# A change to a kernel

A Trainium2 kernel in Tile for eight cores. Each change is traced through the code before it is run; then its result is given, and at the end why.

## The inputs

From the reference program:

~~~python
D_MODEL = 1024
BATCH = 1
SEQ = 1024
DEPTH = 1
MIX_WIDTH = D_MODEL
C_CONV = MIX_WIDTH // 2
CONV_HEADS = 8
C_POOL = MIX_WIDTH - C_CONV
POOL_WINDOWS = (2, 4, 8, 16)
N_POOL_GROUPS = len(POOL_WINDOWS)
POOL_GROUP = C_POOL // N_POOL_GROUPS
CONV_K = 31
D_FF = ((8 * D_MODEL // 3 + 255) // 256) * 256
D_PLE = 256
EPS = 1e-6
kernel_name = "hybrid_conformer_conv_multiscale_pool_block"
_drawn_inputs = setup_float32
def setup_float32(seed: int = 0) -> dict:
    key = jax.random.key(0)
    ks = jax.random.split(key, 20)
    L, D = DEPTH, D_MODEL
    n = lambda k, shape, fan: jax.random.normal(k, shape, jnp.float32) * (fan ** -0.5)
    gain = lambda k, shape: 1.0 + 0.05 * jax.random.normal(k, shape, jnp.float32)
    return {
        "x": jax.random.normal(ks[0], (BATCH, SEQ, D), jnp.float32),
        "p": jax.random.normal(ks[1], (DEPTH, BATCH, SEQ, D_PLE), jnp.float32),
        "g_mix": gain(ks[2], (L, D)),
        "w_in": n(ks[3], (L, D, 2 * C_CONV + C_POOL), D),
        "conv_w": n(ks[4], (L, CONV_K, C_CONV), CONV_K),
        "conv_b": 0.02 * jax.random.normal(ks[5], (L, C_CONV), jnp.float32),
        "ln_g": gain(ks[6], (L, C_CONV)),
        "ln_b": 0.02 * jax.random.normal(ks[7], (L, C_CONV), jnp.float32),
        "pool_w": n(ks[8], (L, N_POOL_GROUPS, POOL_GROUP, POOL_GROUP), POOL_GROUP),
        "pool_scale": gain(ks[9], (L, C_POOL)),
        "w_out": n(ks[10], (L, MIX_WIDTH, D), MIX_WIDTH),
        "g_ffn": gain(ks[11], (L, D)),
        "w_gate_up": n(ks[12], (L, D, 2 * D_FF), D),
        "w_down": n(ks[13], (L, D_FF, D), D_FF),
        "g_ple_gate": gain(ks[14], (L, D)),
        "w_ple_gate": n(ks[15], (L, D, D), D),
        "w_ple_up": n(ks[16], (L, D_PLE, D), D_PLE),
        "g_ple_post": gain(ks[17], (L, D)),
        "g_final": gain(ks[18], (D,)),
    }
def setup_float32(seed=0):
    import zlib
    import numpy as np
    out = dict(_drawn_inputs(seed))
    spreads = {}
    factors = {'conv_b': 3.937, 'ln_b': 8.0, 'g_ple_gate': 8.0, 'g_ple_post': 3.139}
    for name, (base, spread) in spreads.items():
        noise = np.random.default_rng([zlib.crc32(name.encode()), seed]).standard_normal(out[name].shape)
        drawn = base * np.exp(spread * noise) if base else spread * noise
        out[name] = __import__('jax').numpy.asarray(drawn.astype(out[name].dtype))
    for name, factor in factors.items():
        out[name] = (out[name] * factor).astype(out[name].dtype)
    return out
def setup_inputs():
    return {k: jnp.asarray(v).astype(jnp.bfloat16) for k, v in setup_float32(0).items()}
~~~

## The kernel

This version passes the check below.

~~~python
import numpy as np
from concourse import mybir, bass
from concourse.libnrt import PhysicalAddress, get_dma_mask_from_physical, logical_to_physical_core_id
from concourse.masks import make_identity
AF = mybir.ActivationFunctionType
OP = mybir.AluOpType
BF = mybir.dt.bfloat16
F32 = mybir.dt.float32
EPS = 1e-6
FF = 1408
NP = 11
OWN_FIRST = 3
HU = 32
HV = 16
def input_shard_spec():
    return {
        "p": (None, None, ("core_a", "core_b", "hbm"), None),
        "w_down": (None, "hbm", None),
    }
def _count_fix():
    c = np.zeros((8, 128, 64), np.float32)
    t = np.arange(16)
    for r in range(8):
        for g, w in enumerate((2, 4, 8, 16)):
            c[r, :, 16 * g:16 * (g + 1)] = (w / np.minimum(128 * r + t + 1, w))[None, :]
    return c
def _halo_mask():
    m = np.ones((8, 32, 1), np.float32)
    m[0] = 0.0
    return m
def kernel(tc, ins, outs):
    nc = tc.nc
    V, S, G, T = nc.vector, nc.scalar, nc.gpsimd, nc.tensor
    out = outs[0]
    x = ins["x"]
    mtab = nc.inline_tensor(_halo_mask(), name="mtab")
    ctab = nc.inline_tensor(_count_fix(), name="ctab")
    sync_info = mybir.DependencyInfo(mybir.DependencyClass.Sync, mybir.DependencyReason.DATA)
    ET = mybir.EngineType
    with tc.sbuf_pool(name="sb", bufs=1) as sb, \
            tc.tile_pool(name="ps", bufs=8, space=bass.MemoryType.PSUM) as pp, \
            tc.manual_schedule(engines={ET.PE, ET.DVE, ET.Activation, ET.Pool, ET.SP}):
        def bank(name, shape=(128, 512), dt=F32):
            return pp.tile(list(shape), dt, name=name, tag="bank")
        def st(shape, dt, name, **kw):
            return sb.tile(list(shape), dt, name=name, **kw)
        def load(o, i, eng=None):
            return (eng or nc.sync).dma_start(out=o, in_=i)
        def rows(ap):
            return ap.rearrange("(k p) f -> p k f", p=128)
        def mm(o, l, r, start, stop):
            T.matmul(o, l, r, start=start, stop=stop, skip_group_check=True)
        def addr(core):
            phys = logical_to_physical_core_id(core, 0, trn_type="TRN2")
            return phys, PhysicalAddress.from_phys(phys)
        def send(i, target, pairs):
            for arm in tc.SwitchCoreId([ET.Pool], n=128):
                r = arm.logical % 8
                to = target(r)
                if to is None:
                    continue
                me, _ = addr(arm.logical)
                phys, pa = addr(arm.logical - r + to)
                mask = 0xffff if phys // 2 == me // 2 else get_dma_mask_from_physical(me, phys)
                for dst, src in pairs:
                    cc.remote_dma(dst(r), src, remote_sem=cc.sems[i if isinstance(i, int) else i(r)], pid=pa.pnc, routing_id=pa.rid,
                                  dma_engine_mask=mask, local_sem=cc.sems[S_L])
                    sent[arm.logical] = sent.get(arm.logical, 0) + bin(mask).count("1")
        def incs(src_rank, dst_rank):
            return 16 if src_rank // 4 == dst_rank // 4 else 8
        xg = st((128, 2, 8, 128), BF, "xg")
        R2 = st((128, 2, 128), F32, "R2")
        recv = st((128, 1024), BF, "recv")
        fin = st((128, 2, 8, 512), BF, "fin")
        fr4 = st((128, 8), F32, "fr4")
        coll = tc.collective(replica_groups=[list(range(8))],
                             shared_outs=[xg[:], R2[:], recv[:], fin[:], fr4[:]], sems=11)
        cc = coll.__enter__()
        S_X, S_R, S_D, S_F, S_L = 0, 1, 2, 2, 10
        sent = {}
        wab = [st((128, 2, 8, 256), BF, f"wab{i}", tag="w12", bufs=4) for i in range(2)]
        def load_ab(i, ba, c, eng=None):
            load(wab[i][:, ba, 4 * c:4 * c + 4, :], rows(ins["w_in"][0, 512 * c:512 * c + 512, 512 * ba + 256 * i:512 * ba + 256 * i + 256]), eng)
        load_ab(0, 1, 0, S)
        gmr = st((8, 128), BF, "gmr")
        load(gmr[:], ins["g_mix"][0].rearrange("(k p) -> k p", p=128), S)
        sa = st((124, 128), BF, "sa")
        load(sa[:], ins["conv_w"][0].rearrange("j (c p) -> (j c) p", p=128), S)
        S.preload_act_table(AF.Silu)
        wz = st((128, 512), BF, "wz")
        V.memset(wz[:], 0.0)
        ident = st((128, 128), BF, "ident")
        make_identity(nc, ident[:])
        nh = st((128, 2), F32, "nh")
        G.memset(nh[:], -0.5)
        wc2 = st((128, 2, 16, 4, 2), BF, "wc2")
        G.memset(wc2[:, :, 15, :, :], 0.0)
        W = HU + 128
        ux = st((128, 4, W), BF, "ux")
        uy = st((128, 4, W), BF, "uy")
        G.memset(ux[:, :, W - 1:W], 0.0)
        G.memset(uy[:, :, W - 1:W], 0.0)
        onesf = st((128, 128), F32, "onesf")
        V.memset(onesf[:], 1.0)
        ones1 = st((1, 128), BF, "ones1")
        V.memset(ones1[:], 1.0)
        onesc = st((128, 1), BF, "onesc")
        V.memset(onesc[:], 1.0)
        hident = st((128, 128), BF, "hident")
        V.tensor_scalar(hident[:], ident[:], 0.5, None, OP.mult)
        hid2 = st((128, 64), BF, "hid2")
        V.tensor_tensor(hid2[:], hident[:, 0:64], hident[:, 64:128], OP.add)
        ssx = st((128, 2), F32, "ssx")
        V.memset(ssx[:], 1.0)
        warm = bank("warm")
        pgm = bank("pgm", (128, 8), BF)
        psw = bank("psw", (128, 124), BF)
        for i in range(7):
            mm(warm[:], wz[:, 0:128], wz[:], True, True)
            if i == 4:
                T.transpose(pgm[:], gmr[:], ident[0:8, 0:8])
                T.transpose(psw[:], sa[:], ident[0:124, 0:124])
            if i == 2:
                pid = nc.partition_id()
        hb = pid % 2
        xr = st((128, 1024), BF, "xr")
        load(xr[:], x[0, bass.ds(pid * 128, 128), :])
        xh = st((HU, 1024), BF, "xh")
        load(xh[:], x[0, bass.ds((pid * 128 + 1024 - HU) % 1024, HU), :])
        wvv = st((128, 8, 512), BF, "wvv", tag="wv8")
        load_ab(0, 1, 1)
        load_ab(0, 0, 0)
        mask = st((HU, 1), F32, "mask")
        load(mask[:], mtab[bass.ds(pid, 1), :, :].rearrange("o p c -> (o p) c"))
        load_ab(0, 0, 1)
        for ba in (1, 0):
            for c in range(2):
                load_ab(1, ba, c)
        convb = st((1, 512), BF, "convb")
        load(convb[:], ins["conv_b"][:, :])
        for c in range(2):
            load(wvv[:, 4 * c:4 * c + 4, :], rows(ins["w_in"][0, 512 * c:512 * c + 512, 1024:1536]))
        poolw = st((128, 4, 128), BF, "poolw")
        load(poolw[:], ins["pool_w"][0].rearrange("g c d -> c g d"))
        psb = st((128, 512), BF, "psb")
        load(psb[:], ins["pool_scale"][:, :].broadcast_to([128, 512]))
        sv = st((24, 128), BF, "sv")
        load(sv[0:4, :], ins["ln_g"][0].rearrange("(k p) -> k p", p=128))
        load(sv[4:8, :], ins["ln_b"][0].rearrange("(k p) -> k p", p=128))
        load(sv[8:16, :], ins["g_ffn"][0].rearrange("(k p) -> k p", p=128))
        load(sv[16:24, :], ins["g_ple_gate"][0].rearrange("(k p) -> k p", p=128))
        cons = st((128, 4, 16), F32, "cons")
        load(cons[:], ctab[bass.ds(pid, 1), :, :].rearrange("o p (g t) -> (o p) g t", g=4))
        wout = st((128, 8, 1024), BF, "wout", tag="wo")
        for c in (1, 0):
            load(wout[:, 4 * c:4 * c + 4, :], rows(ins["w_out"][0, 512 * c:512 * c + 512, :]))
        def rsq(dst, src, scale, f=1.0, n=1):
            tmp = st((128, n), F32, f"rq_{dst.name}")
            V.tensor_scalar(tmp[:], src, scale / (f * f), EPS / (f * f), OP.mult, OP.add)
            G.tensor_tensor(dst[:], tmp[:], nh[:, 0:n], OP.pow)
        gm = st((128, 8), F32, "gm")
        V.tensor_copy(gm[:], pgm[:])
        lo, hi = slice(0, 64), slice(64, 128)
        for h, own, oth in ((0, lo, hi), (1, hi, lo)):
            pw_ = psw[own, :].rearrange("p (j c) -> p j c", c=4)
            V.tensor_copy(wc2[own, h, :, :, :], pw_[:, 0:31:2, :, None].broadcast_to([64, 16, 4, 2]))
            S.activation(wc2[oth, h, 0:15, :, :], pw_[:, 1:30:2, :, None].broadcast_to([64, 15, 4, 2]), AF.Copy)
        W = HU + 128
        hT = st((128, 8, W), BF, "hT")
        junk = st((128, 1024), BF, "junk")
        S.activation(junk[:], xr[:], AF.Square, accum_out=ssx[:, 0:1])
        pt = [bank(f"pt{q}", (128, 4, W), BF) for q in range(2)]
        for k in range(8):
            T.transpose(pt[k // 4][:, k % 4, HU:], xr[:, 128 * k:128 * k + 128], ident[:])
        for k in range(8):
            T.transpose(pt[k // 4][:, k % 4, 0:HU], xh[:, 128 * k:128 * k + 128], ident[0:HU, 0:HU])
        junkh = st((HU, 1024), BF, "junkh")
        V.scalar_tensor_tensor(junkh[:], xh[:], 1.0, xh[:], OP.mult, OP.mult, accum_out=ssx[0:HU, 1:2])
        r1 = st((128, 2), F32, "r1")
        rsq(r1, ssx[:], 1.0 / 1024, n=2)
        for k in range(4):
            V.tensor_scalar(hT[:, k, :], pt[0][:, k, :], gm[:, k:k + 1], None, OP.mult)
        for k in range(4, 8):
            S.activation(hT[:, k, :], pt[1][:, k - 4, :], AF.Copy, scale=gm[:, k:k + 1])
        diag = st((128, 4, 2, 16, 64), BF, "diag", tag="dg")
        wv = wc2[:].rearrange("p h m c o -> p c h m o")
        hi2 = hid2[:].rearrange("p (m o) -> p m o", o=2)
        def dg(e, c, h):
            e.tensor_tensor(diag[:, c, h].rearrange("p j (m o) -> p j m o", o=2),
                            hi2[:, None, :, :].broadcast_to([128, 16, 32, 2]),
                            wv[:, c, h, :, None, :].broadcast_to([128, 16, 32, 2]), OP.mult)
        dg1 = st((128, 128), F32, "dg1")
        dgh = st((HU, HU), F32, "dgh")
        V.tensor_scalar(dg1[:], ident[:], r1[:, 0:1], None, OP.mult)
        V.tensor_scalar(dgh[:], ident[0:HU, 0:HU], r1[0:HU, 1:2], mask[:, 0:1], OP.mult, OP.mult)
        for c in (1, 2, 3):
            dg(G, c, 1)
        dg(V, 0, 0)
        pb = [bank(f"pb{i}", (128, 2, W)) for i in range(2)]
        pa = [bank(f"pa{i}", (128, 2, W)) for i in range(2)]
        pR1 = bank("pR1", (128, W))
        R1 = st((128, W), F32, "R1")
        def ab_mms(i, ba):
            p = (pa, pb)[ba][i]
            for k in range(8):
                for m in range(2):
                    mm(p[:, m, :], wab[i][:, ba, k, 128 * m:128 * m + 128], hT[:, k, :], k == 0 and m == 0, k == 7)
        ab_mms(0, 1)
        mm(pR1[:, HU:], onesf[:], dg1[:], True, True)
        mm(pR1[:, 0:HU], onesf[0:HU, :], dgh[:], False, True)
        S.activation(R1[:], pR1[:], AF.Copy)
        ab_mms(0, 0)
        ab_mms(1, 1)
        ab_mms(1, 0)
        E = HV + 128
        v = st((128, 4, E), BF, "v")
        tb = st((128, 4, W), BF, "tb")
        ar = st((128, 4, W), BF, "ar")
        R1b = R1[:, None, :].broadcast_to([128, 2, W])
        def u_tb(i):
            sl = slice(2 * i, 2 * i + 2)
            V.tensor_tensor(tb[:, sl, :], pb[i][:], R1b, OP.mult)
            S.activation(tb[:, sl, :], tb[:, sl, :], AF.Tanh, scale=0.5)
        def u_out(i, mid):
            sl = slice(2 * i, 2 * i + 2)
            V.tensor_tensor(ar[:, sl, :], pa[i][:], R1b, OP.mult)
            mid()
            for own, oth, t in ((slice(0, 64), slice(64, 128), ux), (slice(64, 128), slice(0, 64), uy)):
                V.scalar_tensor_tensor(t[own, sl, :], tb[own, sl, :], 1.0, ar[own, sl, :], OP.add, OP.mult)
                S.activation(t[oth, sl, 0:W - 1], t[own, sl, 1:W], AF.Copy)
        u_tb(0)
        dg(V, 0, 1)
        u_out(0, lambda: None)
        u_tb(1)
        dg(V, 1, 0)
        u_out(1, lambda: dg(V, 2, 0))
        dg(V, 3, 0)
        pv = [bank(f"pv{i}", (128, 2, E)) for i in range(2)]
        def v_mms(k0, k1):
            for k in range(k0, k1):
                for m in range(4):
                    mm(pv[m // 2][:, m % 2, :], wvv[:, k, 128 * m:128 * m + 128], hT[:, k, HU - HV:], k == 0 and m % 2 == 0, k == 7)
        py = [bank(f"py{i}", (128, 256)) for i in range(2)]
        bst = st((128, 2, 6), F32, "bst")
        mixT = st((128, 8, 128), BF, "mixT")
        def conv(c):
            p = py[c // 2]
            if c % 2 == 0:
                mm(p[:], ones1[:], convb[:, 128 * c:128 * c + 256], True, False)
            for h, t in ((0, ux), (1, uy)):
                o = 128 * (c % 2) + 64 * h
                for m in range(16):
                    mm(p[:, o:o + 64], t[:, c, 2 * m + 2:2 * m + 130], diag[:, c, h, m, :], False, m == 15)
        pw = st((128, 4, 128), BF, "pw")
        V.tensor_tensor(pw[:], poolw[:], psb[:].rearrange("p (g d) -> p g d", g=4), OP.mult)
        conv(0)
        v_mms(0, 4)
        conv(1)
        v_mms(4, 8)
        for i in range(2):
            V.tensor_tensor(v[:, 2 * i:2 * i + 2, :], pv[i][:], R1[:, None, HU - HV:].broadcast_to([128, 2, E]), OP.mult)
        V.bn_stats(bst[:, 0, :], py[0][:])
        s2 = st((128, 4, E), BF, "s2")
        s4 = st((128, 3, E), BF, "s4")
        V.tensor_tensor(s2[:, :, 1:E], v[:, :, 1:E], v[:, :, 0:E - 1], OP.add)
        V.tensor_tensor(s4[:, :, 3:E], s2[:, 1:4, 3:E], s2[:, 1:4, 1:E - 2], OP.add)
        chunks = [(0, 3), (3, 6), (6, 9), (9, 11)]
        wgu = []
        def load_gu(ci):
            a, b = chunks[ci]
            w = (b - a) * 128
            wgu.append(st((128, 2, 8, w), BF, f"wgu{a}", tag="w12", bufs=4))
            return [load(wgu[ci][:, s], rows(ins["w_gate_up"][0, :, bass.ds(hb * FF + (s * 2816 + a * 128), w)])) for s in range(2)]
        load_gu(0)
        load_gu(1)
        conv(2)
        psv = bank("psv", (128, 24), BF)
        T.transpose(psv[:], sv[:], ident[0:24, 0:24])
        cols = st((128, 24), F32, "cols")
        S.activation(cols[:], psv[:], AF.Copy)
        conv(3)
        V.bn_stats(bst[:, 1, :], py[1][:])
        pq = bank("pq", (128, 4, 128))
        pq2 = bank("pq2", (128, 4, 128))
        for g in range(4):
            mm(pq2[:, g, :], pw[:, g, :], v[:, g, HV:], g == 0, True)
        vq = st((128, 4, 128), F32, "vq")
        S.activation(vq[:], pq2[:], AF.Copy)
        first = True
        for g, srcs in ((0, [s2[:, 0, HV:]]), (1, [s4[:, 0, HV:]]),
                        (2, [s4[:, 1, HV - 4 * i:E - 4 * i] for i in range(2)]),
                        (3, [s4[:, 2, HV - 4 * i:E - 4 * i] for i in range(4)])):
            for i, s in enumerate(srcs):
                mm(pq[:, g, :], pw[:, g, :], s, first, i == len(srcs) - 1)
                first = False
        mv = st((128, 2), F32, "mv")
        V.bn_aggr(mv[:], bst[:])
        rl = st((128, 1), F32, "rl")
        rsq(rl, mv[:, 1:2], 1.0)
        V.tensor_tensor(pq[:, :, 0:16], pq[:, :, 0:16], cons[:], OP.mult)
        for g, w in enumerate((2, 4, 8, 16)):
            V.scalar_tensor_tensor(mixT[:, 4 + g, :], pq[:, g, :], 1.0 / w, vq[:, g, :], OP.mult, OP.subtract)
        LG, LB, GF, GP = 0, 4, 8, 16
        po = [bank(f"po{i}", (128, 2, 128)) for i in range(4)]
        for m in range(8):
            mm(po[m // 2][:, m % 2, :], xr[:, 128 * m:128 * m + 128], ident[:], m % 2 == 0, False)
        yn = st((128, 512), BF, "yn")
        za = st((128, 2, 128), BF, "za")
        pyt = [bank(f"pyt{i}", (128, 2, 128), BF) for i in range(2)]
        def q_part(k):
            for m in range(8):
                mm(po[m // 2][:, m % 2, :], wout[:, k, 128 * m:128 * m + 128], mixT[:, k, :], False, False)
        def yn_t(i):
            V.tensor_scalar(yn[:, 256 * i:256 * i + 256], py[i][:], mv[:, 0:1], rl[:, 0:1], OP.subtract, OP.mult)
            for c in range(2):
                T.transpose(pyt[i][:, c, :], yn[:, 256 * i + 128 * c:256 * i + 128 * c + 128], ident[:])
        for k in range(4, 7):
            q_part(k)
        yn_t(0)
        q_part(7)
        yn_t(1)
        for c in range(2):
            S.activation(mixT[:, c, :], pyt[0][:, c, :], AF.Silu, scale=cols[:, LG + c:LG + c + 1], bias=cols[:, LB + c:LB + c + 1])
        for c in range(2):
            V.tensor_scalar(za[:, c, :], pyt[1][:, c, :], cols[:, LG + 2 + c:LG + 3 + c], cols[:, LB + 2 + c:LB + 3 + c], OP.mult, OP.add)
        S.activation(mixT[:, 2:4, :], za[:], AF.Silu)
        for k in range(2):
            q_part(k)
        for i in range(4):
            for k in range(2, 4):
                for m in range(2 * i, 2 * i + 2):
                    mm(po[i][:, m % 2, :], wout[:, k, 128 * m:128 * m + 128], mixT[:, k, :], False, k == 3)
        x1 = st((128, 8, 128), BF, "x1")
        sq = st((128, 8, 128), BF, "sq")
        for i in range(4):
            for m in range(2 * i, 2 * i + 2):
                g = cols[:, GF + m:GF + m + 1]
                if i % 2 == 0:
                    V.tensor_scalar(xg[:, 0, m, :], po[i][:, m % 2, :], g, None, OP.mult)
                else:
                    xgcp = S.activation(xg[:, 0, m, :], po[i][:, m % 2, :], AF.Copy, scale=g)
        pair = lambda r: r ^ 1
        send(S_X, pair, [(lambda r: xg[:, 1], xg[:, 0])])
        for i in (1, 3, 0, 2):
            S.activation(sq[:, 2 * i:2 * i + 2, :], po[i][:], AF.Square)
        for i in (0, 2, 1, 3):
            V.tensor_copy(x1[:, 2 * i:2 * i + 2, :], po[i][:])
        def gu_mm(i, s, half, ps):
            ci = next(c for c, (a, b) in enumerate(chunks) if a <= i < b)
            a = chunks[ci][0]
            for k in range(8):
                lhs = wgu[ci][:, s, k, 128 * (i - a):128 * (i - a) + 128]
                if half is None:
                    mm(ps[:, s, :, :], lhs, xg[:, :, k, :], k == 0 and s == 0, k == 7)
                else:
                    mm(ps[:, s, half, :], lhs, xg[:, half, k, :], k == 0 and s == 0 and half == 0, k == 7)
        act = st((128, NP, 2, 128), BF, "act")
        gub = {}
        for i in range(OWN_FIRST):
            gub[i] = bank(f"gu{i}", (128, 2, 2, 128))
        for s in range(2):
            for i in range(OWN_FIRST):
                gu_mm(i, s, 0, gub[i])
                if (s, i) == (0, 1):
                    pss = bank("pss", (128, 1))
                    for k in range(8):
                        mm(pss[:], sq[:, k, :], onesc[:], k == 0, k == 7)
                    r2 = st((128, 1), F32, "r2")
                    rsq(r2, pss[:], 1.0 / 1024)
                    dg2 = st((128, 128), F32, "dg2")
                    V.tensor_scalar(dg2[:], ident[:], r2[:, 0:1], None, OP.mult)
                if (s, i) == (1, 2):
                    pR = bank("pR", (128, 128))
                    mm(pR[:], onesf[:], dg2[:], True, True)
                    r2cp = V.tensor_copy(R2[:, 0, :], pR[:])
                    send(S_R, pair, [(lambda r: R2[:, 1], R2[:, 0])])
        def gate_load(ld, ins):
            tc.add_manual_dep(ld.ins, ins.ins.name, sync_info, reason="leave the queues free for the pair exchange")
        gate_load(load_gu(2)[0], xgcp)
        gate_load(load_gu(3)[0], r2cp)
        wpg = st((128, 8, 1024), BF, "wpg", tag="wo")
        wpl = [load(wpg[:, 4 * c:4 * c + 4, :], rows(ins["w_ple_gate"][0, 512 * c:512 * c + 512, :])) for c in range(2)]
        wdn = st((128, NP, 1024), BF, "wdn", tag="dg")
        for a, b in ((0, 4), (4, 8), (8, 11)):
            load(wdn[:, a:b, :], rows(ins["w_down"][0, 128 * a:128 * b, :]))
        prow = st((128, 256), BF, "prow")
        load(prow[:], ins["p"][0, 0])
        wpu = st((128, 2, 1024), BF, "wpu", tag="wv8")
        load(wpu[:], rows(ins["w_ple_up"][0]))
        gpost = st((128, 1024), BF, "gpost")
        load(gpost[:], ins["g_ple_post"][:, :].broadcast_to([128, 1024]))
        gfin = st((128, 1024), BF, "gfin")
        load(gfin[:], ins["g_final"].rearrange("(o f) -> o f", o=1).broadcast_to([128, 1024]))
        cc.wait_inc(cc.sems[S_X], 16, acquire=[xg[:, 1]])
        cc.wait_inc(cc.sems[S_R], 16, acquire=[R2[:, 1]])
        R2b = R2[:].rearrange("p h t -> p (h t)")[:, None, :].broadcast_to([128, 2, 256])
        for i in range(NP):
            if i in gub:
                ps = gub[i]
                for s in range(2):
                    gu_mm(i, s, 1, ps)
            else:
                ps = bank(f"gu{i}", (128, 2, 2, 128))
                for s in range(2):
                    gu_mm(i, s, None, ps)
            t = st((128, 2, 256), BF, "gut", tag="gut", bufs=3)
            V.tensor_tensor(t[:], ps[:].rearrange("p s h t -> p s (h t)"), R2b, OP.mult)
            sg = st((128, 256), BF, "sg", tag="sg", bufs=3)
            S.activation(sg[:], t[:, 0, :], AF.Silu)
            V.tensor_tensor(act[:, i].rearrange("p h t -> p (h t)"), sg[:], t[:, 1, :], OP.mult)
            if i >= 7:
                for k in range(2 * (i - 7), 2 * (i - 7) + 2):
                    V.tensor_scalar(wpg[:, k, :], wpg[:, k, :], cols[:, GP + k:GP + k + 1], None, OP.mult)
        snd = st((128, 1024), BF, "snd")
        pd = [bank(f"pd{i}") for i in range(2)]
        for k in range(NP):
            for i in range(2):
                mm(pd[i][:], act[:, k, 1, :], wdn[:, k, 512 * i:512 * i + 512], k == 0, k == NP - 1)
        V.tensor_copy(snd[:, 0:512], pd[0][:])
        S.activation(snd[:, 512:1024], pd[1][:], AF.Copy)
        send(S_D, pair, [(lambda r: recv[:], snd[:])])
        ppT = bank("ppT", (128, 2, 128), BF)
        for k in range(2):
            T.transpose(ppT[:, k, :], prow[:, 128 * k:128 * k + 128], ident[:])
        pT = st((128, 2, 128), BF, "pT")
        V.tensor_copy(pT[:], ppT[:])
        p2s = [(0, 512), (512, 768), (768, 1024)]
        p2 = [bank(f"p2{i}", (128, b - a)) for i, (a, b) in enumerate(p2s)]
        for k in range(4):
            mm(p2[0][:], act[:, k, 0, :], wdn[:, k, 0:512], k == 0, False)
        pe = [bank(f"pe{i}") for i in range(2)]
        for i in range(2):
            for k in range(2):
                mm(pe[i][:], pT[:, k, :], wpu[:, k, 512 * i:512 * i + 512], k == 0, k == 1)
        sse = st((128, 2), F32, "sse")
        for i in range(2):
            S.activation(junk[:, 0:512], pe[i][:], AF.Square, accum_out=sse[:, i:i + 1])
        sse1 = st((128, 1), F32, "sse1")
        V.tensor_tensor(sse1[:], sse[:, 0:1], sse[:, 1:2], OP.add)
        re = st((128, 1), F32, "re")
        rsq(re, sse1[:], 1.0 / 1024, f=0.5)
        e = st((128, 1024), BF, "e")
        for i in range(2):
            V.scalar_tensor_tensor(e[:, 512 * i:512 * i + 512], pe[i][:], re[:, 0:1], gpost[:, 512 * i:512 * i + 512], OP.mult, OP.mult)
        for k in range(4, NP):
            mm(p2[0][:], act[:, k, 0, :], wdn[:, k, 0:512], False, False)
        x2r = st((128, 1024), BF, "x2r")
        x2T = st((128, 8, 128), BF, "x2T")
        ss2 = st((128, 3), F32, "ss2")
        ce = st((128, 1024), BF, "ce")
        cc.wait_inc(cc.sems[S_D], 16, acquire=[recv[:]])
        def residual(i):
            a, b = p2s[i]
            for m in range(a // 128, b // 128):
                mm(p2[i][:, 128 * m - a:128 * m - a + 128], x1[:, m, :], ident[:], False, False)
            mm(p2[i][:], ident[:], recv[:, a:b], False, True)
        residual(0)
        V.tensor_copy(x2r[:, 0:512], p2[0][:])
        S.activation(junk[:, 0:512], p2[0][:], AF.Square, accum_out=ss2[:, 0:1])
        V.tensor_tensor(ce[:, 0:512], e[:, 0:512], p2[0][:], OP.add)
        px = [bank(f"px{i}", (128, 4, 128), BF) for i in range(2)]
        for k in range(NP):
            mm(p2[1][:], act[:, k, 0, :], wdn[:, k, 512:768], k == 0, False)
        residual(1)
        for m in range(4):
            T.transpose(px[0][:, m, :], x2r[:, 128 * m:128 * m + 128], ident[:])
        S.activation(x2T[:, 0:4, :], px[0][:], AF.Copy)
        V.tensor_copy(x2r[:, 512:768], p2[1][:])
        S.activation(junk[:, 512:768], p2[1][:], AF.Square, accum_out=ss2[:, 1:2])
        V.tensor_tensor(ce[:, 512:768], e[:, 512:768], p2[1][:], OP.add)
        for k in range(NP):
            mm(p2[2][:], act[:, k, 0, :], wdn[:, k, 768:1024], k == 0, False)
        residual(2)
        for m in range(2):
            T.transpose(px[1][:, m, :], x2r[:, 512 + 128 * m:512 + 128 * m + 128], ident[:])
        V.tensor_copy(x2T[:, 4:6, :], px[1][:, 0:2, :])
        S.activation(x2r[:, 768:1024], p2[2][:], AF.Copy)
        pgs = [(0, 512), (512, 896), (896, 1024)]
        pg = [bank(f"pg{i}", (128, b - a)) for i, (a, b) in enumerate(pgs)]
        def gate(i, k0, k1):
            a, b = pgs[i]
            for k in range(k0, k1):
                mm(pg[i][:], x2T[:, k, :], wpg[:, k, a:b], k == 0, k == 7)
        gate(0, 0, 4)
        for m in range(2, 4):
            T.transpose(px[1][:, m, :], x2r[:, 512 + 128 * m:512 + 128 * m + 128], ident[:])
        V.tensor_copy(x2T[:, 6:8, :], px[1][:, 2:4, :])
        S.activation(junk[:, 768:1024], p2[2][:], AF.Square, accum_out=ss2[:, 2:3])
        gate(0, 4, 8)
        gate(1, 0, 8)
        gate(2, 0, 8)
        ss2s = st((128, 1), F32, "ss2s")
        V.tensor_reduce(ss2s[:], ss2[:], mybir.AxisListType.X, OP.add)
        r3 = st((128, 1), F32, "r3")
        rsq(r3, ss2s[:], 1.0 / 1024, f=0.5)
        V.tensor_tensor(ce[:, 768:1024], e[:, 768:1024], p2[2][:], OP.add)
        x3 = st((128, 1024), BF, "x3")
        x3g = st((128, 1024), BF, "x3g")
        th = st((128, 1024), BF, "th")
        ob = st((128, 1024), BF, "ob")
        ss4 = st((128, 3), F32, "ss4")
        ss4e = st((128, 1), F32, "ss4e")
        ms4 = st((128, 1), F32, "ms4")
        r4 = st((128, 1), F32, "r4")
        def blk(i):
            return slice(*pgs[i])
        def tanh(i):
            S.activation(th[:, blk(i)], pg[i][:], AF.Tanh, scale=r3[:, 0:1])
        def gate_e(i):
            V.tensor_tensor(th[:, blk(i)], th[:, blk(i)], e[:, blk(i)], OP.mult)
        def add(i):
            V.tensor_tensor(x3[:, blk(i)], th[:, blk(i)], ce[:, blk(i)], OP.add)
        def square_v(i):
            V.scalar_tensor_tensor(junk[:, blk(i)], x3[:, blk(i)], 1.0 / 1024, x3[:, blk(i)], OP.mult, OP.mult, accum_out=ss4[:, i:i + 1])
        def square_s(i):
            S.activation(th[:, blk(i)], x3[:, blk(i)], AF.Square, scale=1.0 / 32, accum_out=ss4[:, i:i + 1])
        def scale_g(e_, a, b):
            e_.tensor_tensor(x3g[:, a:b], x3[:, a:b], gfin[:, a:b], OP.mult)
        root = lambda r: 0 if r else None
        sem = lambda r: S_F + r
        tanh(0)
        gate_e(0)
        tanh(1)
        tanh(2)
        add(0)
        square_s(0)
        scale_g(V, 0, 512)
        send(sem, root, [(lambda r: fin[:, 0, r, :], x3g[:, 0:512])])
        gate_e(1)
        gate_e(2)
        add(1)
        square_s(1)
        add(2)
        V.tensor_scalar(ss4e[:], ss4[:, 0:1], EPS, None, OP.add)
        square_v(2)
        V.scalar_tensor_tensor(ms4[:], ss4[:, 1:2], ss4[:, 2:3], ss4e[:], OP.add, OP.add)
        scale_g(V, 512, 1024)
        G.tensor_tensor(r4[:], ms4[:], nh[:, 0:1], OP.pow)
        send(sem, root, [(lambda r: fin[:, 1, r, :], x3g[:, 512:1024])])
        send(sem, root, [(lambda r: fr4[:, r:r + 1], r4[:])])
        for i in range(2):
            V.tensor_scalar(ob[:, 512 * i:512 * i + 512], x3g[:, 512 * i:512 * i + 512], r4[:, 0:1], None, OP.mult)
        for arm in tc.SwitchCoreId([ET.Pool], n=128):
            cc.wait_inc(cc.sems[S_L], sent[arm.logical], block_collective=True,
                        acquire_for_writing=[xg[:, 0], R2[:, 0], snd[:], x3g[:], r4[:]])
            if arm.logical % 8 == 0:
                for r in range(1, 8):
                    cc.wait_inc(cc.sems[S_F + r], 3 * incs(r, 0), acquire=[fin[:, 0, r, :], fin[:, 1, r, :], fr4[:, r:r + 1]])
        coll.__exit__(None, None, None)
        osb = st((128, 8, 1024), BF, "osb", tag="dg")
        with tc.If(pid == 0):
            for i in range(2):
                load(out[0, 0:128, 512 * i:512 * i + 512], ob[:, 512 * i:512 * i + 512])
            for r in (1, 4, 5, 2, 3, 6, 7):
                V.tensor_scalar(osb[:, r, :].rearrange("p (c f) -> p c f", c=2), fin[:, :, r, :], fr4[:, r:r + 1], None, OP.mult)
                load(out[0, 128 * r:128 * r + 128, :], osb[:, r, :])
~~~

## The check

Each version is built for the chip and then run in the instruction-level simulator with its race detector on. The run must end, and the outputs must be finite and agree with the reference within bounds. A version can fail by a data race, a semaphore race, a deadlock, NaN or inf, wrong values, a read of memory that it has not written, or a refusal by the build. The simulator fills memory that was never written with NaN and refuses most reads of bytes that still belong to an earlier tile. Tile gives a tile its slot at its first write; tiles of one tag take their slots in the order in which the code first writes them, while other ready work may be reordered; a deadlock over slots is found when the kernel is built.

## Change 1, to the kernel above

~~~diff
--- before.py
+++ after.py
@@ -163,7 +163,7 @@
         lo, hi = slice(0, 64), slice(64, 128)
         for h, own, oth in ((0, lo, hi), (1, hi, lo)):
             pw_ = psw[own, :].rearrange("p (j c) -> p j c", c=4)
-            V.tensor_copy(wc2[own, h, :, :, :], pw_[:, 0:31:2, :, None].broadcast_to([64, 16, 4, 2]))
+            G.tensor_copy(wc2[own, h, :, :, :], pw_[:, 0:31:2, :, None].broadcast_to([64, 16, 4, 2]))
             S.activation(wc2[oth, h, 0:15, :, :], pw_[:, 1:30:2, :, None].broadcast_to([64, 15, 4, 2]), AF.Copy)
         W = HU + 128
         hT = st((128, 8, W), BF, "hT")
@@ -254,12 +254,10 @@
         pw = st((128, 4, 128), BF, "pw")
         V.tensor_tensor(pw[:], poolw[:], psb[:].rearrange("p (g d) -> p g d", g=4), OP.mult)
         conv(0)
-        v_mms(0, 4)
+        v_mms(0, 8)
         conv(1)
-        v_mms(4, 8)
         for i in range(2):
             V.tensor_tensor(v[:, 2 * i:2 * i + 2, :], pv[i][:], R1[:, None, HU - HV:].broadcast_to([128, 2, E]), OP.mult)
-        V.bn_stats(bst[:, 0, :], py[0][:])
         s2 = st((128, 4, E), BF, "s2")
         s4 = st((128, 3, E), BF, "s4")
         V.tensor_tensor(s2[:, :, 1:E], v[:, :, 1:E], v[:, :, 0:E - 1], OP.add)
@@ -272,14 +270,13 @@
             wgu.append(st((128, 2, 8, w), BF, f"wgu{a}", tag="w12", bufs=4))
             return [load(wgu[ci][:, s], rows(ins["w_gate_up"][0, :, bass.ds(hb * FF + (s * 2816 + a * 128), w)])) for s in range(2)]
         load_gu(0)
-        load_gu(1)
+        gu1 = load_gu(1)
         conv(2)
         psv = bank("psv", (128, 24), BF)
         T.transpose(psv[:], sv[:], ident[0:24, 0:24])
         cols = st((128, 24), F32, "cols")
         S.activation(cols[:], psv[:], AF.Copy)
-        conv(3)
-        V.bn_stats(bst[:, 1, :], py[1][:])
+        V.bn_stats(bst[:, 0, :], py[0][:])
         pq = bank("pq", (128, 4, 128))
         pq2 = bank("pq2", (128, 4, 128))
         for g in range(4):
@@ -293,13 +290,15 @@
             for i, s in enumerate(srcs):
                 mm(pq[:, g, :], pw[:, g, :], s, first, i == len(srcs) - 1)
                 first = False
+        V.tensor_tensor(pq[:, :, 0:16], pq[:, :, 0:16], cons[:], OP.mult)
+        for g, w in enumerate((2, 4, 8, 16)):
+            V.scalar_tensor_tensor(mixT[:, 4 + g, :], pq[:, g, :], 1.0 / w, vq[:, g, :], OP.mult, OP.subtract)
+        conv(3)
+        V.bn_stats(bst[:, 1, :], py[1][:])
         mv = st((128, 2), F32, "mv")
         V.bn_aggr(mv[:], bst[:])
         rl = st((128, 1), F32, "rl")
         rsq(rl, mv[:, 1:2], 1.0)
-        V.tensor_tensor(pq[:, :, 0:16], pq[:, :, 0:16], cons[:], OP.mult)
-        for g, w in enumerate((2, 4, 8, 16)):
-            V.scalar_tensor_tensor(mixT[:, 4 + g, :], pq[:, g, :], 1.0 / w, vq[:, g, :], OP.mult, OP.subtract)
         LG, LB, GF, GP = 0, 4, 8, 16
         po = [bank(f"po{i}", (128, 2, 128)) for i in range(4)]
         for m in range(8):
@@ -361,7 +360,7 @@
         for s in range(2):
             for i in range(OWN_FIRST):
                 gu_mm(i, s, 0, gub[i])
-                if (s, i) == (0, 1):
+                if (s, i) == (0, 2):
                     pss = bank("pss", (128, 1))
                     for k in range(8):
                         mm(pss[:], sq[:, k, :], onesc[:], k == 0, k == 7)
@@ -376,8 +375,9 @@
                     send(S_R, pair, [(lambda r: R2[:, 1], R2[:, 0])])
         def gate_load(ld, ins):
             tc.add_manual_dep(ld.ins, ins.ins.name, sync_info, reason="leave the queues free for the pair exchange")
-        gate_load(load_gu(2)[0], xgcp)
-        gate_load(load_gu(3)[0], r2cp)
+        gate_load(gu1[1], xgcp)
+        gate_load(load_gu(2)[0], r2cp)
+        load_gu(3)
         wpg = st((128, 8, 1024), BF, "wpg", tag="wo")
         wpl = [load(wpg[:, 4 * c:4 * c + 4, :], rows(ins["w_ple_gate"][0, 512 * c:512 * c + 512, :])) for c in range(2)]
         wdn = st((128, NP, 1024), BF, "wdn", tag="dg")
@@ -452,12 +452,11 @@
         def residual(i):
             a, b = p2s[i]
             for m in range(a // 128, b // 128):
-                mm(p2[i][:, 128 * m - a:128 * m - a + 128], x1[:, m, :], ident[:], False, False)
-            mm(p2[i][:], ident[:], recv[:, a:b], False, True)
+                mm(p2[i][:, 128 * m - a:128 * m - a + 128], x1[:, m, :], ident[:], False, True)
+            V.tensor_tensor(x2r[:, a:b], p2[i][:], recv[:, a:b], OP.add)
+            S.activation(junk[:, a:b], x2r[:, a:b], AF.Square, accum_out=ss2[:, i:i + 1])
+            V.tensor_tensor(ce[:, a:b], e[:, a:b], x2r[:, a:b], OP.add)
         residual(0)
-        V.tensor_copy(x2r[:, 0:512], p2[0][:])
-        S.activation(junk[:, 0:512], p2[0][:], AF.Square, accum_out=ss2[:, 0:1])
-        V.tensor_tensor(ce[:, 0:512], e[:, 0:512], p2[0][:], OP.add)
         px = [bank(f"px{i}", (128, 4, 128), BF) for i in range(2)]
         for k in range(NP):
             mm(p2[1][:], act[:, k, 0, :], wdn[:, k, 512:768], k == 0, False)
@@ -465,17 +464,13 @@
         for m in range(4):
             T.transpose(px[0][:, m, :], x2r[:, 128 * m:128 * m + 128], ident[:])
         S.activation(x2T[:, 0:4, :], px[0][:], AF.Copy)
-        V.tensor_copy(x2r[:, 512:768], p2[1][:])
-        S.activation(junk[:, 512:768], p2[1][:], AF.Square, accum_out=ss2[:, 1:2])
-        V.tensor_tensor(ce[:, 512:768], e[:, 512:768], p2[1][:], OP.add)
         for k in range(NP):
             mm(p2[2][:], act[:, k, 0, :], wdn[:, k, 768:1024], k == 0, False)
         residual(2)
         for m in range(2):
             T.transpose(px[1][:, m, :], x2r[:, 512 + 128 * m:512 + 128 * m + 128], ident[:])
         V.tensor_copy(x2T[:, 4:6, :], px[1][:, 0:2, :])
-        S.activation(x2r[:, 768:1024], p2[2][:], AF.Copy)
-        pgs = [(0, 512), (512, 896), (896, 1024)]
+        pgs = [(0, 512), (512, 832), (832, 1024)]
         pg = [bank(f"pg{i}", (128, b - a)) for i, (a, b) in enumerate(pgs)]
         def gate(i, k0, k1):
             a, b = pgs[i]
@@ -485,7 +480,6 @@
         for m in range(2, 4):
             T.transpose(px[1][:, m, :], x2r[:, 512 + 128 * m:512 + 128 * m + 128], ident[:])
         V.tensor_copy(x2T[:, 6:8, :], px[1][:, 2:4, :])
-        S.activation(junk[:, 768:1024], p2[2][:], AF.Square, accum_out=ss2[:, 2:3])
         gate(0, 4, 8)
         gate(1, 0, 8)
         gate(2, 0, 8)
@@ -493,7 +487,6 @@
         V.tensor_reduce(ss2s[:], ss2[:], mybir.AxisListType.X, OP.add)
         r3 = st((128, 1), F32, "r3")
         rsq(r3, ss2s[:], 1.0 / 1024, f=0.5)
-        V.tensor_tensor(ce[:, 768:1024], e[:, 768:1024], p2[2][:], OP.add)
         x3 = st((128, 1024), BF, "x3")
         x3g = st((128, 1024), BF, "x3g")
         th = st((128, 1024), BF, "th")
~~~

### Trace

1. The hunks in order.
- H1: the copy into `wc2[own, h]` from `pw_` moves from `V` to `G`. It touches `psw` and `wc2`.
- H2: `v_mms(0, 4)` and `v_mms(4, 8)` merge into `v_mms(0, 8)`; `bn_stats` of `py[0]` leaves this place. Banks `pv`, `py`; tile `bst`.
- H3: `load_gu(1)` is named `gu1`; `conv(3)` and the second `bn_stats` leave; the first `bn_stats` lands here.
- H4: the `pq` fix-up and the `mixT[:, 4 + g]` writes move up; `conv(3)` and `bn_stats` of `py[1]` follow them.
- H5: the `pss` block moves from `(0, 1)` to `(0, 2)`; tag `bank`, tiles `r2`, `dg2`.
- H6: the manual dependencies move: `gu1[1]` on `xgcp`, `load_gu(2)[0]` on `r2cp`, `load_gu(3)` ungated; tag `w12`.
- H7: `residual` drops the `recv` matmul, adds `recv` on `V` into `x2r`, and holds the Square and the `ce` add.
- H8, H9, H10: the old `x2r`, `ss2`, `ce` lines go; `pgs` becomes (0, 512), (512, 832), (832, 1024).

2. H1, operand legality. Which memory does the moved copy read? The source is defined one line above: `pw_ = psw[own, :].rearrange("p (j c) -> p j c", c=4)`. The tile comes from `psw = bank("psw", (128, 124), BF)`, and `bank` returns `pp.tile(...)`, where `pp` is `tc.tile_pool(name="ps", bufs=8, space=bass.MemoryType.PSUM)`. It is written by `T.transpose(psw[:], sa[:], ident[0:124, 0:124])`. `G` is `nc.gpsimd`. Trip h=0 reads `psw[0:64]`, trip h=1 reads `psw[64:128]`; both are views of one PSUM bank. No line copies `psw` to SBUF first. The Trainium skill, in PSUM — Partial Sum Buffer, states that GpSimd has no read or write port on PSUM and that any GpSimd operation with a PSUM operand fails the verifier of the compiler back end. The call names the engine explicitly and does not go through `nc.any`, so nothing reroutes it. The other `G` instructions all use SBUF only: `memset` on `nh`, `wc2`, `ux`, `uy`, the `pow` on `tmp` and `ms4`, and `dg(G, c, 1)` on `hid2`, `wc2`, `diag`. The new line is an operand that the hardware rules forbid, met at build time on h=0.

3. H2, accumulation in `pv`. For k=0, m=0 starts `pv[0]` and m=2 starts `pv[1]`; m=1 and m=3 carry no start and overwrite columns whose bits were just cleared. Each bank holds 2 × 144 fp32 = 1152 B. Trips k=1 to 7 add. `conv(1)` writes `py[0]`, another bank, so merging the two halves alters no flag. `wvv[:, 4:8]` is loaded by the c=1 DMA, written earlier in the code.

4. H2 to H4, `bst`. Slot 0 is written after `conv(0)` and `conv(1)` completed `py[0]`; slot 1 after `conv(3)`. `V.bn_aggr(mv[:], bst[:])` follows both. `py[1]` is started in `conv(2)` by the bias matmul over 256 columns; `conv(3)` adds onto columns 128 to 255 with bits set. The matmuls in between target `psv`, `pq2`, `pq`, separate tiles, so those bits survive.

5. H4, bank count. Can eight slots run out? At `conv(2)` the live tiles are `py[0]`, `py[1]` and at most `pv[0]`, `pv[1]`, whose readers come before. `psv`, `pq2`, `pq` bring seven at most. The four `po` tiles come later: `py[0]`, `py[1]` stay until `yn_t`, giving six, and `pyt[0]`, `pyt[1]` make eight. `pq` and `pq2` are released by readers that now come even earlier in the code, and those readers need nothing from `po`. The count reaches eight and no further.

6. H5. Now `gub[0]`, `gub[1]`, `gub[2]` take slots before `pss`. With four `po` tiles that is 4 + 3 + 1 = 8. `pyt` was read by the Silu and `za` lines before. `po` is released by the `sq` and `x1` lines, which wait on no `gub` matmul. `dg2` is written at (0, 2) and read at (1, 2), three trips later. `pR` needs a ninth tile only after `pss` and `po` are free.

7. H6, a possible cycle. `gu1[1]` loads `wgu[1][:, 1]` on the sync queue and now waits for `xgcp`, the last ScalarE copy into `xg[:, 0, 7]`. Does `xgcp` need a sync load placed after `gu1[1]`? Its chain needs `wout`, `sv`, `cons`, `poolw`, `psb`, `convb`, all issued before `load_gu(0)`. The next sync loads are those of `load_gu(2)`. `r2cp` needs `wgu[0]`, from `load_gu(0)`, issued before `gu1`. `wgu[1]` covers i = 3 to 5 and is first read in the `NP` loop. Tag `w12` has four slots: `wab0`, `wab1`, `wgu0`, `wgu3`; `wgu6` and `wgu9` take the `wab` slots, freed after `ab_mms`. No cycle forms from these lines.

8. H7, operands and flags. `V.tensor_tensor(x2r[:, a:b], p2[i][:], recv[:, a:b], OP.add)` has one PSUM input, which the rule for VectorE permits, and writes SBUF. Shapes: i=0 is 512 columns, i=1 and i=2 are 256 each, on both sides. The `x1` matmuls have `start=False` and add where k == 0 set the bits; the stop flag on each changes nothing on the chip according to the same PSUM page. `cc.wait_inc(cc.sems[S_D], 16, acquire=[recv[:]])` stands before `residual(0)`, so the read of `recv` follows the acquire.

9. H7 to H10, coverage. `x2r`, `ce` get columns 0:512, 512:768, 768:1024 from the three calls; `ss2` gets columns 0, 1, 2. `px[0]` reads `x2r[:, 0:512]`, `px[1]` reads 512:768 and then 768:1024, each after its `residual`. `tensor_reduce` over `ss2` comes after `residual(2)`. `ce` and `ss2` now use the bf16-rounded `x2r`, one added rounding of about 2^-9 relative. `junk[:, 0:512]` is rewritten on ScalarE, a tracked tile write.

10. `pgs`. Widths are 512, 320, 192 fp32, so 2048, 1280 and 768 B, each within a bank. The blocks cover 0 to 1024 without gap. `scale_g(V, 512, 1024)` follows `add(1)` and `add(2)`, and `ss4` still gets three columns.

11. Weighing. Steps 3 to 10 close: flags, slots, dependencies and coverage hold. Step 2 does not close: `G.tensor_copy` reads `psw`, a PSUM tile, on every schedule, and the rule is checked while building, before any simulation. The forecast is a refusal by the build at that copy.

Verdict before the run: the build refuses it (chance of passing: 2 in 100).

### Result

The version was refused by the build.

~~~text
ValueError: I-198 (InstTensorCopy): ins[0], tensor 'psw_147', is in PSUM, which the Pool engine (nc.gpsimd) cannot read or write, and the compiler refuses it. Issue this instruction on nc.vector or nc.scalar, or give it a tensor in SBUF
~~~

## Trying a fix

Step 2 found this fault: 'psw_147' is the bank tile `psw`, and ins[0] of I-198 is its view `pw_` in the moved `G.tensor_copy`. A repair that leaves this copy's source in PSUM needs an engine that reads PSUM. `V` fits, since `S` already makes the `oth` copies. No other printed `G` line has a PSUM operand.

~~~diff
--- before.py
+++ after.py
@@ -164,5 +164,5 @@
         for h, own, oth in ((0, lo, hi), (1, hi, lo)):
             pw_ = psw[own, :].rearrange("p (j c) -> p j c", c=4)
-            G.tensor_copy(wc2[own, h, :, :, :], pw_[:, 0:31:2, :, None].broadcast_to([64, 16, 4, 2]))
+            V.tensor_copy(wc2[own, h, :, :, :], pw_[:, 0:31:2, :, None].broadcast_to([64, 16, 4, 2]))
             S.activation(wc2[oth, h, 0:15, :, :], pw_[:, 1:30:2, :, None].broadcast_to([64, 15, 4, 2]), AF.Copy)
         W = HU + 128
~~~

VectorE may read `psw`, and the line is again the one that passed before the change, so the refusal goes. All other hunks stay. The main remaining risk is `gate_load(gu1[1], xgcp)`, which makes a load wait for an instruction written later; the loads that `xgcp` needs stand earlier on the sync queue. The slots of `bank` stay at eight, and the rounding of `x2r` to bf16 before the Square is small. Chance of passing: 77 in 100.

The patched version passed the check.

The pass confirms that the patch cures the fault for the check and that the other hunks hold with it; no hunk was tested alone, and the version was not run on a chip. It gives up the move to `G`, which an SBUF copy of `psw` would have kept. One phrase is too wide, "stand earlier on the sync queue": `load_ab(0, 1, 0, S)`, `gmr` and `sa` are issued by `S`.

## Why change 1 failed

GpSimd has no port on PSUM, so no ordering, slot or semaphore can make such an operand legal. The rule is stated by the build's message and by the Trainium skill in PSUM — Partial Sum Buffer. Before the change the copy ran on `V`, and VectorE, like the ScalarE of the `S.activation` beside it, may read PSUM.

On a chip. The build refuses this version, so no program exists and nothing reaches a chip.

The trace in hindsight. Step 2 decided it, and the refusal bears it out. Its "met at build time on h=0" is likely, but the message does not name the trip. The failing version was refused, so it tested none of steps 3 to 10. The patched version keeps the edits that those steps weigh and passes, which bears out their verdict on flags, slots and dependencies for the check, as a whole and not hunk by hunk.

To carry over. When a change moves an instruction to `nc.gpsimd`, follow each operand, through views such as `rearrange` and `broadcast_to`, back to the pool that allocated it; an operand from a PSUM pool is refused at build.
